# A change to a kernel

A Trainium2 kernel in raw Bass. Each change is traced through the code before it is run; then its result is given, and at the end why.

## The inputs

From the reference program:

~~~python
D_MODEL = 1024
BATCH = 1
SEQ = 1024
DEPTH = 2
CHUNK = 64
ROPE_THETA = 10000.0
NORM_EPS = 1e-6
M_HEADS = 4
M_DQK = 64
M_DV = 128
CONV_K = 4
S_QHEADS = 8
S_KVHEADS = 2
S_HD = 64
S_WINDOW = 128
C_HEADS = 8
C_Q_LORA = 384
C_KV_LORA = 256
C_NOPE = 128
C_ROPE = 64
C_DV = 128
Q_BLOCK = 128
M_QK_W = M_HEADS * M_DQK
M_V_W = M_HEADS * M_DV
S_Q_W = S_QHEADS * S_HD
S_KV_W = S_KVHEADS * S_HD
MIX_EVEN = M_V_W + S_Q_W
MIX_ODD = C_HEADS * C_DV
EVEN_WIDTHS = (M_QK_W, M_QK_W, M_V_W, M_V_W, 2 * M_HEADS, S_Q_W, S_KV_W, S_KV_W, MIX_EVEN)
E_IN = sum(EVEN_WIDTHS)
ODD_WIDTHS = (C_Q_LORA, C_KV_LORA, C_ROPE, MIX_ODD)
O_IN = sum(ODD_WIDTHS)
N_EVEN = (DEPTH + 1) // 2
N_ODD = DEPTH // 2
kernel_name = "hybrid_mlstm_swa_mla_stream"
_drawn_inputs = setup_inputs
def setup_inputs(seed: int = 0) -> dict:
    key = jax.random.key(seed)
    ks = jax.random.split(key, 20)
    nrm = jax.random.normal
    D = D_MODEL
    f_bias = 3.0 + 0.5 * nrm(ks[6], (N_EVEN, M_HEADS))
    i_bias = 0.1 * nrm(ks[7], (N_EVEN, M_HEADS))
    return {
        'x': nrm(ks[0], (BATCH, SEQ, D)),
        'c': nrm(ks[1], (BATCH, D)),
        'ada_w': nrm(ks[2], (DEPTH, D, 3 * D)) * D ** -0.5,
        'ada_b': 0.02 * nrm(ks[3], (DEPTH, 3 * D)),
        'norm_g': 1.0 + 0.1 * nrm(ks[4], (DEPTH, D)),
        'e_w_in': nrm(ks[5], (N_EVEN, D, E_IN)) * D ** -0.5,
        'e_conv_w': nrm(ks[8], (N_EVEN, CONV_K, 2 * M_QK_W)) * CONV_K ** -0.5,
        'e_gate_b': jnp.concatenate([i_bias, f_bias], axis=-1),
        'e_head_g': 1.0 + 0.1 * nrm(ks[9], (N_EVEN, M_V_W)),
        'e_sinks': 0.5 * nrm(ks[10], (N_EVEN, S_QHEADS)),
        'e_w_out': nrm(ks[11], (N_EVEN, MIX_EVEN, D)) * MIX_EVEN ** -0.5,
        'o_w_in': nrm(ks[12], (N_ODD, D, O_IN)) * D ** -0.5,
        'o_q_g': 1.0 + 0.1 * nrm(ks[13], (N_ODD, C_Q_LORA)),
        'o_kv_g': 1.0 + 0.1 * nrm(ks[14], (N_ODD, C_KV_LORA)),
        'o_w_uq': nrm(ks[15], (N_ODD, C_Q_LORA, C_HEADS * (C_NOPE + C_ROPE))) * C_Q_LORA ** -0.5,
        'o_w_ukv': nrm(ks[16], (N_ODD, C_KV_LORA, C_HEADS * (C_NOPE + C_DV))) * C_KV_LORA ** -0.5,
        'o_w_out': nrm(ks[17], (N_ODD, MIX_ODD, D)) * MIX_ODD ** -0.5,
        'final_g': 1.0 + 0.1 * nrm(ks[18], (D,)),
    }
def setup_inputs(seed=0):
    import zlib
    import numpy as np
    out = dict(_drawn_inputs(seed))
    spreads = {}
    factors = {'ada_b': 2.777, 'e_head_g': 2.852, 'e_sinks': 8.0, 'o_q_g': 8.0}
    for name, (base, spread) in spreads.items():
        noise = np.random.default_rng([zlib.crc32(name.encode()), seed]).standard_normal(out[name].shape)
        drawn = base * np.exp(spread * noise) if base else spread * noise
        out[name] = __import__('jax').numpy.asarray(drawn.astype(out[name].dtype))
    for name, factor in factors.items():
        out[name] = (out[name] * factor).astype(out[name].dtype)
    return out
~~~

## The kernel

This version passes the check below. Parts that the changes do not touch are left out, as marked.

~~~python
from contextlib import ExitStack
import concourse.bass as bass
from concourse import mybir
F32 = mybir.dt.float32
F32R = mybir.dt.float32r
BF16 = mybir.dt.bfloat16
I32 = mybir.dt.int32
ALU = mybir.AluOpType
ACT = mybir.ActivationFunctionType
AX = mybir.AxisListType.X
P = 128
S, D = 1024, 1024
T = S // P
KD = D // P
CW = 256
EPS = 1e-6
M_HEADS, M_DQK, M_DV, CONV_K = 4, 64, 128, 4
S_QH, S_KVH, S_HD = 8, 2, 64
S_G = S_QH // S_KVH
C_HEADS, C_QL, C_KVL, C_NOPE, C_ROPE, C_DV = 8, 384, 256, 128, 64, 128
KQ, KKV = C_QL // P, C_KVL // P
M_SCALE = M_DQK ** -0.5
S_SCALE = S_HD ** -0.5
C_SCALE = (C_NOPE + C_ROPE) ** -0.5
VW = M_DV + 2
E_Q, E_K, E_V, E_O, E_IF = 0, 256, 512, 1024, 1536
E_SQ, E_SK, E_SV, E_Z = 1544, 2056, 2184, 2312
O_CQ, O_CKV, O_KR, O_Z = 0, 384, 640, 704
CRW = 768
FLAT = 2112
NPSUM = 8
CPT = 4
SPLITS = ("kTE", "aqTE", "apTE", "yTE", "qrTE", "pqTE", "pkTE", "pvE", "mpTE", "cTE")
ACT_KINDS = frozenset(("csilu", "ws", "xsq", "hx", "kvgE", "rowsB", "aex", "cols", "mqkE", "silu", "mvE", "vsp", "mBE",
                       "hsq", "moE", "zE", "latE", "lsq", "mex") + SPLITS)
DVE_KINDS = frozenset(("ones", "adaA", "adaP", "adaE", "rs", "xh", "hx", "kvgE", "sqE", "pqE", "gTE", "rowsA", "rows", "asm",
# ... lines 37 to 60 left out
CHUNKS = chunks()
LAT_W = {0: CW, 1: CW, 2: 192}
def ada_part(l, c, q):
    return [("adaP", l, c, q)] if q else [("adaA", l, c)]
def with_ada(steps, *lc):
    part = len(steps) // 4
    out = steps[:2]
    for q in range(4):
        out += ada_part(*lc, q) + steps[2 + q * part:2 + (q + 1) * part]
    return out + steps[2 + 4 * part:] + [("adaM", *lc), ("adaE", *lc)]
def spread(a, b):
    out, n = [], 0
    for i, step in enumerate(a):
        out.append(step)
        while n < len(b) * (i + 1) // len(a):
            out.append(b[n])
            n += 1
    return out + b[n:]
def proj(kind, *key):
    out = []
    for i in range(T + 1):
        if i < T:
            out.append((kind, *key, i))
        if i >= 1:
            out.append((kind + "E", *key, i - 1))
    return out
def window_attention():
    units = [(i, g, ap) for i in range(T) for g in range(2) for ap in range(2)]
    at = {4: (0, 10), 10: (0, 11), 16: (1, 0), 22: (1, 1), 28: (1, 2)}
    n, o = len(units), []
    for t in range(n + 6):
        unit = lambda lag: [units[t - lag]] if 0 <= t - lag < n else []
        for u in unit(0):
            if u[1] == 0 and u[2] == 0:
                o += [("aqT", u[0])]
            if t == 0:
                o += [("aqTE", u[0])]
            o.append(("asc", *u))
        o += [("asm", *u) for u in unit(1)]
        o += [("aex", *u) for u in unit(1)]
        o += [("ano", *u) for u in unit(4)]
        for u in unit(2):
            o += [("apT", *u), ("apTE", *u)]
        o += [("apv", *u) for u in unit(3)]
        if t + 1 < n and units[t + 1][1:] == (0, 0):
            o += [("aqT", units[t + 1][0]), ("aqTE", units[t + 1][0])]
        for q in range(4):
            if t - q in at:
                o += ada_part(*at[t - q], q)
        if t - 4 in at:
            o += [("adaM", *at[t - 4]), ("adaE", *at[t - 4])]
    seen, out = set(), []
    for step in o:
        if step not in seen:
            out.append(step)
        seen.add(step)
    return out
def memory_cells(p):
    o = []
    for t in range(T + 2):
        if 1 <= t < T:
            o.append(("mC", p, t - 1))
        if t < T:
            o += [("vsp", p, t), ("mB", p, t)]
        if 1 <= t < T:
            o.append(("mCE", p, t - 1))
        if t < T - 1:
            o.append(("kN", p, t))
        if t < T:
            o.append(("mS", p, t))
        if 2 <= t <= T + 1:
            o.append(("mOE", p, t - 2))
        if 1 <= t <= T:
            o.append(("mO", p, t - 1))
        if t < T - 1:
            o.append(("kNE", p, t))
        if t < T:
            o += [("mBE", p, t), ("mSE", p, t)]
        if 2 <= t <= T + 1:
            o.append(("hsq", p, t - 2))
    return o + [("mfin", p)]
def memory_inputs(p):
    o = []
    for which in range(2):
        for half in range(2):
            o += [("mqk", p, which, half), ("mqkE", p, which, half)]
        o += [("conv", p, which), ("silu", p, which), ("qksp", p, which)]
    return o
def latent_attention():
    head = {}
    for h in range(C_HEADS):
        pre = []
        if h % 2 == 0:
            pre.append(("ql", h // 2))
            for half in range(2):
                pre += [("qrT", h // 2, half), ("qrTE", h // 2, half)]
        for what in ("pqT", "pkT"):
            for half in range(2):
                pre += [(what, h, half), (what + "E", h, half)]
        head[h] = pre
    units = [(h, i) for h in range(C_HEADS) for i in range(T)]
    n, o = len(units), []
    for t in range(n + 6):
        unit = lambda lag: [units[t - lag]] if 0 <= t - lag < n else []
        for h, i in unit(0):
            if i == 0:
                o += head[h]
            o += [("msc", h, i, b) for b in range(i // 4 + 1)]
        o += [("msm", *u) for u in unit(1)]
        o += [("mex", *u) for u in unit(1)]
        o += [("mno", *u) for u in unit(4)]
        for h, i in unit(2):
            for b in range(i // 4 + 1):
                o += [("mpT", h, i, b), ("mpTE", h, i, b)]
        for h, i in unit(3):
            if i == 0:
                for half in range(2):
                    o += [("pv", h, half), ("pvE", h, half)]
            o += [("mpv", h, i, b) for b in range(i // 4 + 1)]
    return o
def plan():
    o = []
    def norm(l, half):
        for i in range(4 * half, 4 * half + 4):
            o.append(("xsq", l, i))
        o.append(("rs", l, half))
        for i in range(4 * half, 4 * half + 4):
            o.append(("xh", l, i))
    def hidden(l):
        for half in range(2):
            for k in range(KD + 1):
                if k < KD:
                    o.append(("xT", l, k, half))
                if k:
                    o.append(("hx", l, k - 1, half))
    def out_layer(l):
        for half in range(2):
            for k in range(KD + 1):
                if k < KD:
                    o.append(("yT", l, k, half))
                if k:
                    o.append(("yTE", l, k - 1, half))
            for i in range(4 * half, 4 * half + 4):
                o.append(("xl", l + 2, i))
        for oc in range(4):
            o.extend(proj("po", l, oc))
    o += [("ones",), ("csilu",)]
    for c in range(8):
        for q in range(4):
            o += ada_part(0, c, q)
        if c:
            o += [("adaM", 0, c - 1), ("adaE", 0, c - 1)]
        if c == 2:
            norm(0, 0)
        if c == 5:
            norm(0, 1)
    o += [("adaM", 0, 7), ("adaE", 0, 7)]
    hidden(0)
    o += with_ada(proj("kvg"), 0, 8)
    for half in range(2):
        o += [("gT", half), ("gTE", half), ("kT", half), ("kTE", half)]
    o += with_ada(proj("sq", 0), 0, 9)
    o += [("rowsA",), ("rowsB",), ("rows",)]
    o += proj("sq", 1)
    o += window_attention()
    o += [("colsT",), ("colsE",), ("cols",)]
    o += memory_inputs(0)
    o += with_ada(proj("mv", 0), 1, 3)
    o += spread(memory_cells(0), proj("z", 0, 2) + with_ada(proj("z", 0, 3), 1, 4))
    o += [("mscale", 0, i) for i in range(T)]
    o += memory_inputs(1)
    o += with_ada(proj("mv", 1), 1, 5)
    o += spread(memory_cells(1), proj("mo", 0) + with_ada(proj("z", 0, 0), 1, 6))
    o += [("mscale", 1, i) for i in range(T)]
    o += with_ada(proj("mo", 1), 1, 7)
    o += proj("z", 0, 1)
    out_layer(0)
    for i in range(T):
        o.append(("xs", i))
    norm(1, 0)
    norm(1, 1)
    hidden(1)
    for c in range(3):
        o += with_ada(proj("lat", c), 1, 8 + c)
    for i in range(T):
        o.append(("lsq", i))
    o += with_ada(proj("z", 1, 0), 1, 11)
    o.append(("lrs",))
    o += spread(proj("z", 1, 1), [("lsc", i) for i in range(T)])
    for z in range(2, 4):
        o += proj("z", 1, z)
    for k in range(6):
        for half in range(2):
            o += [("cT", k, half), ("cTE", k, half)]
    for s in proj("pq"):
        o.append(s)
        if s[0] == "pqE":
            o.append(("qs", s[1]))
    o += latent_attention()
    out_layer(1)
    o.append(("fg",))
    for half in range(2):
        for i in range(4 * half, 4 * half + 4):
            o.append(("xsq", 2, i))
        o.append(("rs", 2, half))
        for i in range(4 * half, 4 * half + 4):
            o.append(("fin", 2, i))
    uses = {}
    for at, step in enumerate(o):
        if chunk_of(step) is not None:
            uses.setdefault(chunk_of(step), []).append(at)
    names = list(uses)
    ins = {uses[names[0]][0] - 40: [("ws", 0)]}
# ... lines 274 to 277 left out
        assert at <= uses[names[n]][0]
        ins.setdefault(at, []).append(("ws", n))
    final = []
    for at, step in enumerate(o):
        final += ins.get(at, []) + [step]
    stages = [s for s in final if s[0] in ("ws", "adaA")]
    out, n = [("wl", 0), ("wl", 1)] + [("xl", 0, i) for i in range(T)], 2
    for step in final:
        out.append(step)
        if step[0] in ("ws", "adaA") and n < len(stages):
            out.append(("wl", n))
            n += 1
    return out, names, stages
def chunk_of(s):
    k = s[0]
    if k == "kvg":
        return "kvg"
    if k in ("sq", "mqk", "mv", "mo", "lat"):
        return s[0], s[1]
    if k == "z":
        return "z", s[1], s[2]
    if k == "po":
        return "out", s[1], s[2]
    if k == "pq":
        return "uqr"
    if k in ("pqT", "pkT", "pv"):
        return "hp", s[1] // 2
    return None
BANKS = {"asc": (0, 1, 2), "aqT": (3, 4, 5), "apT": (3, 4, 5), "apv": (6, 7),
# ... lines 307 to 331 left out
def banks_of(step):
    if freeing(step) is None:
        return 0
    if step[0] in ("mS", "mO", "gT"):
        return 2
    if step[0] == "mpv":
        return 1 if step[3] == 0 else 0
    return 1
def trunk(nc, x, ada_w, ada_b, e_in, head_g, sinks, e_out, o_in, uq, ukv, o_out, final_g, columns, gate_b,
          rope, ident_in, small_in, out):
    order, chunk_names, stages = plan()
    nth, seen = {}, {}
    for s in order:
        nth[s] = seen.get(s[0], 0)
        seen[s[0]] = nth[s] + 1
    job, jobs = {}, []
    filled_at = {}
# ... lines 349 to 395 left out
    qr_dram = nc.dram_tensor("q_rot_scratch", (S, C_HEADS * C_ROPE), F32, kind="Internal").ap()
    x1_dram = nc.dram_tensor("x1_scratch", (S, D), F32, kind="Internal").ap()
    ctx = ExitStack()
    with ctx:
        def sb(name, shape, dt=F32, at=None):
            return (at or ctx).enter_context(nc.sbuf_tensor(name, shape, dt))
        def pair(name, shape, at=None):
            return sb(name + "_hi", shape, F32R, at), sb(name + "_lo", shape, F32R, at)
        bank = [ctx.enter_context(nc.psum_tensor(f"bank{b}", [P, 512], F32)) for b in range(NPSUM)]
        def sem(name):
            return ctx.enter_context(nc.semaphore(name))
        stage = [sb(f"stage{b}", [P, FLAT]) for b in range(2)]
        wsplit = [pair(f"w{b}", [P, FLAT]) for b in range(2)]
        rows = sb("rows", [P, 2, T, 512])
        bias_row = sb("ada_bias_row", [1, 2, CW])
        acc = sb("ada_acc", [P, 2, CW])
        gate_bc = sb("gate_bc", [P, D])
        ident = sb("ident", [P, P])
# ... lines 414 to 417 left out
        rope_sb = sb("rope_cs", [P, T, 2 * S_HD])
        cols_in = sb("columns", [P, 45])
# ... lines 420 to 436 left out
        hg = sb("head_g_bc", [P, M_HEADS * M_DV], F32, even)
        gate_b_col = sb("gate_bias_col", [M_HEADS, 2], F32, even)
        sink_bc = sb("sink_bc", [P, S_QH], F32, even)
# ... lines 440 to 451 left out
        qsT = pair("s_qT", [P, S_G, P], win)
# ... lines 453 to 475 left out
        craw = sb("c_rows", [P, T, CRW], F32, lat)
        lat.close()
        late = ExitStack()
        cT = pair("c_T", [P, 6, S], late)
        qrT = pair("c_qrT", [P, S], late)
# ... lines 481 to 484 left out
        cp = sb("c_probs", [P, 2, S], F32, late)
# ... lines 486 to 488 left out
        filled = sem("psum_filled")
        vector_done = {}
# ... lines 491 to 499 left out
        dve_step = sem("vector_step")
        act_step = sem("scalar_step")
        const_in = sem("constants_in")
        even_in = sem("even_constants_in")
# ... lines 504 to 512 left out
        def bank_of(*step, m=0):
            return bank[bank_no[job[step] + m]]
        def grow(n):
            return rows[0:M_HEADS, 0, 2 * n:2 * n + 2, :].rearrange("p t d -> p (t d)")
        kn = rows[:, 0, 6:8, :].rearrange("p t d -> p (t d)").rearrange("p (t d) -> p t d", d=P)
        def split_dst(step):
            k, r = step[0], step[1:]
            cols = lambda half: slice(512 * half, 512 * half + 512)
            if k == "kTE":
                return [a[:, cols(r[0])] for a in ksT]
            if k == "aqTE":
                return [a[:, :, :].rearrange("p a q -> p (a q)") for a in qsT]
            if k == "apTE":
                return [a[:, :, 0:2, :] if r[0] else a[:, :, 1:2, :] for a in spT[nth[step] % 2]]
            if k == "yTE":
                return [a[:, r[1], cols(r[2])] for a in hT]
            if k == "cTE":
                return [a[:, r[0], cols(r[1])] for a in cT]
            if k == "qrTE":
                return [a[:, cols(r[1])] for a in qrT]
            if k == "pqTE":
                return [a[:, cols(r[1])] for a in qmain]
            if k == "pkTE":
                return [a[:, cols(r[1])] for a in kT]
            if k == "pvE":
                return [vT[:, 4 * r[1]:4 * r[1] + 4, m, :] for m in range(2)]
            n = min(4, r[1] + 1 - 4 * r[2])
            return [a[:, 0:n, :].rearrange("p t d -> p (t d)") for a in cpT[nth[step] % CPT]]
        def shaped(b, step):
            if step[0] == "apTE":
                v = b[:, :].rearrange("p (j k q) -> p j k q", j=2, k=2)
                return v if step[1] else v[:, :, 1:2, :]
            if step[0] == "mpTE":
                return b[:, 0:P * min(4, step[2] + 1 - 4 * step[3])]
            if step[0] == "pvE":
                return b[:, :].rearrange("p (t d) -> p t d", d=P)
            return b[:, :]
        CONSTS = 16 * 4
        EVEN_CONSTS = 16 * 3
        block = ctx.enter_context(nc.Block())
        @block.sync
        def _(sp_eng):
            def const(dst, src, s_):
                sp_eng.dma_start(dst, src).then_inc(s_, 16)
            for step in order:
                k = step[0]
                if k == "xl":
# ... lines 560 to 562 left out
                    if l == 3:
                        sp_eng.wait_ge(filled, filled_at["yT", 1, KD - 1, i // 4])
                        sp_eng.wait_ge(x_out[i], 16)
                    src = x1_dram if l == 3 else x
                    sp_eng.dma_start(rows[:, :, i, :], src[i * P:(i + 1) * P, :].rearrange("p (a d) -> p a d", a=2))\
                        .then_inc(x_in[i], 16)
                    if l == 0 and i == 3:
                        const(cols_in[:, :], columns, const_in)
                        const(ident[:, :], ident_in, const_in)
                        const(rope_sb[:, :, :], rope.rearrange("(t p) c -> p t c", p=P), const_in)
                        const(gate_bc[:, 0:640], small_in, const_in)
                        const(hg[:, :], head_g.rearrange("a d -> (a d)").partition_broadcast(P), even_in)
                        const(sink_bc[:, :], sinks.rearrange("a d -> (a d)").partition_broadcast(P), even_in)
                        const(gate_b_col[:, :], gate_b, even_in)
                elif k == "wl":
                    n = step[1]
                    what = stages[n]
                    if n >= 2:
                        before = stages[n - 2]
                        if before[0] == "ws":
# ... lines 583 to 585 left out
                    buf = stage[n % 2]
                    if what[0] == "adaA":
                        _, l, cc = what
                        sp_eng.dma_start(buf[:, 0:KD * CW].rearrange("p (k w) -> p k w", k=KD),
# ... lines 590 to 600 left out
                elif k == "xs":
                    i = step[1]
                    sp_eng.wait_ge(vector_done["poE"], nth["poE", 0, 3, i] + 1)
                    sp_eng.dma_start(x1_dram[i * P:(i + 1) * P, :].rearrange("p (a d) -> p a d", a=2),
                                     rows[:, :, i, :]).then_inc(x_out[i], 16)
                elif k == "qs":
                    i = step[1]
                    sp_eng.wait_ge(vector_done["pqE"], nth["pqE", i] + 1)
                    sp_eng.dma_start(qr_dram[i * P:(i + 1) * P, :], cp[:, i % 2, 0:512]).then_inc(qrot_out[i % 2], 16)
                elif k == "ql":
# ... lines 611 to 614 left out
                    else:
                        sp_eng.wait_ge(filled, filled_at["qrT", a - 1, 1])
                    sp_eng.dma_start(qrow[:, :, :], qr_dram.rearrange("(t p) c -> p t c", p=P)[:, :, P * a:P * (a + 1)])\
                        .then_inc(qrot_in, 16)
# ... lines 619 to 622 left out
                elif k == "fg":
                    sp_eng.wait_ge(filled, filled_at["yT", 1, 0, 0])
                    sp_eng.dma_start(final_bc[:, :], final_g.partition_broadcast(P)).then_inc(final_in, 16)
            sp_eng.wait_ge(y_out, 16 * T)
        @block.gpsimd
        def _(pool):
            for step in order:
                if step[0] == "ws":
                    n = step[1]
                    size = max(b[0] + b[1] * b[2] for b in CHUNKS[chunk_names[n]])
                    pool.wait_ge(scalar_done[step[0]], nth[step] + 1)
                    nc.gpsimd.tensor_tensor(wsplit[n % 2][1][:, 0:size], stage[stage_no[step] % 2][:, 0:size],
                                            wsplit[n % 2][0][:, 0:size].bitcast(F32), ALU.subtract)\
                        .then_inc(split_done, 1)
                elif step[0] == "vsp":
                    _, p, i = step
                    pool.wait_ge(scalar_done[step[0]], nth[step] + 1)
                    nc.gpsimd.tensor_tensor(vm[i % 2][1][:, :, 0:M_DV],
                                            rows[:, 0, i, CW * p:CW * (p + 1)].rearrange("p (h d) -> p h d", h=2),
                                            vm[i % 2][0][:, :, 0:M_DV].bitcast(F32), ALU.subtract)\
                        .then_inc(v_split, 1)
        @block.tensor
        def _(pe):
            def start(step, m=0):
                n = job[step] + m
                if before_in_bank[n] is not None:
                    free, who = freeing(jobs[before_in_bank[n]])
                    if who == "dve":
                        pe.wait_ge(vector_done[free[0]], nth[free] + 1)
                    else:
                        pe.wait_ge(scalar_done[free[0]], nth[free] + 1)
                return bank[bank_no[n]]
            def mm3(o, a, b, at, bt, first, last, **kw):
                pe.matmul(o, a[0][at], b[0][bt], start=first, stop=False, **kw)
                pe.matmul(o, a[0][at], b[1][bt], start=False, stop=False, **kw)
                return pe.matmul(o, a[1][at], b[0][bt], start=False, stop=last, **kw)
            def mm_wide(wide, narrow, a, at, both, hi, first, last):
                pe.matmul(wide, a[0][at], both, start=first, stop=last, skip_group_check=True)
                return pe.matmul(narrow, a[1][at], hi, start=False, stop=last, skip_group_check=True)
            def weights(name):
                pe.wait_ge(split_done, chunk_no[name] + 1)
                return wsplit[chunk_no[name] % 2]
            def project(step, name, i, width):
                o = start(step)
                w = weights(name)
                for k in range(KD):
                    last = mm3(o[:, 0:width], hT, w, (slice(None), k, slice(i * P, (i + 1) * P)),
                               (slice(None), slice(k * width, (k + 1) * width)), k == 0, k == KD - 1)
                last.then_inc(filled, 1)
            def turn4(step, srcs, n=4):
                o = start(step)
                for j, src in enumerate(srcs):
                    if src is not None:
                        last = pe.transpose(o[:, j * P:(j + 1) * P], src, ident[:, :])
                last.then_inc(filled, 1)
            pe.wait_ge(const_in, CONSTS)
            pe.wait_ge(vector_done["ones"], nth["ones",] + 1)
            for step in order:
# ... lines 681 to 701 left out
                elif k == "gT":
                    half = r[0]
                    pe.wait_ge(scalar_done["kvgE"], nth["kvgE", 4 * half + 3] + 1)
                    for m in range(2):
                        o = start(step, m)
                        for ii in range(4):
                            last = pe.transpose(o[0:M_HEADS, ii * P:(ii + 1) * P],
                                                ifn[:, 4 * half + ii, M_HEADS * m:M_HEADS * (m + 1)], ident[:, :])
                        last.then_inc(filled, 1)
                elif k == "kT":
                    pe.wait_ge(vector_done["kvgE"], nth["kvgE", 4 * r[0] + 3] + 1)
                    turn4(step, [kn[:, i, :] for i in range(4 * r[0], 4 * r[0] + 4)])
                elif k == "aqT":
                    pe.wait_ge(vector_done["sqE"], nth["sqE", 1, r[0]] + 1)
                    turn4(step, [rows[:, 1, r[0], j * P:(j + 1) * P] for j in range(4)])
                elif k == "asc":
                    i, g, ap = r
                    pe.wait_ge(vector_done["aqTE"], nth["aqTE", i] + 1)
                    pe.wait_ge(vector_done["kTE"], nth["kTE", 1 if i > 3 else 0] + 1)
                    o = start(step)
                    part = slice(64 * g, 64 * g + 64)
                    lo_key, at = ((i - 1) * P, 0) if i else (0, P)
                    for j in range(2):
                        dst = o[:, 256 * j + at:256 * j + 256]
                        mm3(dst, qsT, ksT, (part, 2 * ap + j, slice(None)), (part, slice(lo_key, (i + 1) * P)), True, False)
                        last = pe.matmul(dst, mask_q[part, :], mask_k[part, at:256], start=False, stop=True)
                    last.then_inc(filled, 1)
                elif k == "apT":
                    i, g, ap = r
                    pe.wait_ge(scalar_done["aex"], nth["aex", i, g, ap] + 1)
                    u = nth["aex", i, g, ap] % 2
                    turn4(step, [sp[:, u, j // 2, (j % 2) * P:(j % 2 + 1) * P] if i or j % 2 else None for j in range(4)])
                elif k == "apv":
                    i, g, ap = r
                    pe.wait_ge(vector_done["apTE"], nth["apTE", i, g, ap] + 1)
                    pe.wait_ge(vector_done["kvgE"], nth["kvgE", i] + 1)
                    o = start(step)
# ... lines 739 to 747 left out
                elif k == "colsT":
                    pe.wait_ge(vector_done["rows"], nth["rows",] + 1)
                    o = start(step)
                    for q, src in enumerate((grow(0), negM[:, :], grow(2))):
# ... lines 752 to 770 left out
                elif k == "mB":
                    p, i = r
                    o = start(step)
                    if p == 0 and i == 0:
                        pe.wait_ge(vector_done["rows"], nth["rows",] + 1)
                    for j in range(2):
                        h = 2 * p + j
# ... lines 778 to 820 left out
                elif k == "yT":
# ... lines 822 to 824 left out
                    else:
                        pe.wait_ge(vector_done["mno"], nth["mno", C_HEADS - 1, T - 1] + 1)
                    turn4(step, [rows[:, kk // 4, i, (kk % 4) * P:(kk % 4 + 1) * P] for i in range(4 * half, 4 * half + 4)])
                elif k == "po":
                    l, oc, i = r
                    pe.wait_ge(vector_done["yTE"], nth["yTE", l, KD - 1, i // 4] + 1)
                    project(step, ("out", l, oc), i, CW)
                elif k == "lat":
                    cc, i = r
                    pe.wait_ge(vector_done["hx"], nth["hx", 1, KD - 1, i // 4] + 1)
                    project(step, ("lat", cc), i, LAT_W[cc])
                elif k == "cT":
                    kk, half = r
                    pe.wait_ge(vector_done["lsc"], nth["lsc", 4 * half + 3] + 1)
                    turn4(step, [craw[:, i, kk * P:(kk + 1) * P] for i in range(4 * half, 4 * half + 4)])
                elif k == "pq":
                    i = r[0]
                    pe.wait_ge(vector_done["cTE"], nth["cTE", 5, 1] + 1)
                    o = start(step)
                    w = weights("uqr")
                    for kk in range(KQ):
                        last = mm3(o[:, :], cT, w, (slice(None), kk, slice(i * P, (i + 1) * P)),
                                   (slice(None), slice(kk * 512, (kk + 1) * 512)), kk == 0, kk == KQ - 1)
                    last.then_inc(filled, 1)
                elif k == "qrT":
                    a, half = r
                    pe.wait_ge(qrot_in, 16 * (a + 1))
                    turn4(step, [qrow[:, i, :] for i in range(4 * half, 4 * half + 4)])
                elif k in ("pqT", "pkT"):
                    h, half = r
                    o = start(step)
                    w = weights(("hp", h // 2))
                    j, kts = h % 2, KQ if k == "pqT" else KKV
                    for kk in range(kts):
                        at = kk * 256 + P * j if k == "pqT" else 768 + kk * 512 + 256 * j
                        row = kk if k == "pqT" else KQ + kk
                        last = mm3(o[:, :], w, cT, (slice(None), slice(at, at + P)),
                                   (slice(None), row, slice(512 * half, 512 * half + 512)), kk == 0, kk == kts - 1)
                    last.then_inc(filled, 1)
                elif k == "pv":
                    h, half = r
                    o = start(step)
# ... lines 867 to 874 left out
                elif k == "msc":
                    h, i, b = r
                    pe.wait_ge(vector_done["pqTE"], nth["pqTE", h, i // 4] + 1)
                    pe.wait_ge(vector_done["pkTE"], nth["pkTE", h, i // 4] + 1)
                    pe.wait_ge(vector_done["qrTE"], nth["qrTE", h // 2, i // 4] + 1)
                    o = start(step)
                    nk = min(512, P * (i + 1) - 512 * b)
# ... lines 882 to 909 left out
        def _(act):
            steps_done = [0]
            def again(ins):
                steps_done[0] += 1
                ins.then_inc(act_step, 1)
                act.wait_ge(act_step, steps_done[0])
            act.wait_ge(const_in, CONSTS)
            before = None
            for step in order:
# ... lines 919 to 936 left out
                elif k == "xsq":
# ... lines 938 to 940 left out
                    else:
                        act.wait_ge(vector_done["poE"], nth["poE", l - 1, 3, i] + 1)
                    nc.scalar.activation(xhat[:, i, :].rearrange("p (a d) -> p a d", a=2), rows[:, :, i, :], ACT.Square,
                                         accum_out=ssq[:, i:i + 1]).then_inc(done, 1)
# ... lines 945 to 960 left out
                elif k in ("kTE", "aqTE", "apTE", "yTE", "qrTE", "pqTE", "pkTE", "pvE", "mpTE", "cTE"):
                    src = (k[:-1], *r)
                    act.wait_ge(filled, filled_at[src])
                    b = bank_of(*src)
                    hi = split_dst(step)[0]
                    if k == "aqTE" and r[0]:
                        act.wait_ge(filled, filled_at["asc", r[0] - 1, 1, 1])
                    if k == "apTE" and nth[step] >= 2:
                        act.wait_ge(filled, filled_at["apv", *order_at[k, nth[step] - 2][1:]])
                    if k == "mpTE" and nth[step] >= CPT:
                        act.wait_ge(filled, filled_at["mpv", *order_at[k, nth[step] - CPT][1:]])
                    scale = latg[:, r[0]:r[0] + 1] if k == "cTE" else 1.0
                    if k == "cTE":
                        act.wait_ge(vector_done["ones"], nth["ones",] + 1)
                    nc.scalar.activation(hi, shaped(b, step), ACT.Copy, scale=scale).then_inc(done, 1)
# ... lines 976 to 979 left out
                elif k == "aex":
                    i, g, ap = r
                    act.wait_ge(vector_done["asm"], nth["asm", *r] + 1)
                    act.wait_ge(filled, filled_at["asc", *r])
                    u = nth[step] % 2
                    st = sst[:, nth[step] % 6, :]
# ... lines 986 to 1090 left out
        def _(dve):
            steps_done = [0]
            def again(ins):
                steps_done[0] += 1
                ins.then_inc(dve_step, 1)
                dve.wait_ge(dve_step, steps_done[0])
            V = nc.vector
            def rotate(dst, src, i, n, done=None):
                cos = rope_sb[:, i:i + 1, 0:64].broadcast_to([P, n, 64])
                a = dtmp[:, 0:64 * n].rearrange("p (n d) -> p n d", d=64)
                b = tmp2[:, 0:64 * n].rearrange("p (n d) -> p n d", d=64)
                V.tensor_tensor(a, src, cos, ALU.mult)
                for m in range(2):
                    sin = rope_sb[:, i:i + 1, 64 + 32 * m:96 + 32 * m].broadcast_to([P, n, 32])
                    last = V.tensor_tensor(b[:, :, 32 * m:32 * m + 32], src[:, :, 32 * (1 - m):32 * (1 - m) + 32], sin, ALU.mult)
                again(last)
                ins = V.tensor_tensor(dst, a, b, ALU.add)
                if done:
                    ins.then_inc(done, 1)
                return ins
            def inverse_root(dst, v, n, done):
# ... lines 1112 to 1114 left out
                for it in range(3):
# ... lines 1116 to 1121 left out
                    else:
                        ins.then_inc(done, 1)
            dve.wait_ge(const_in, CONSTS)
            before = None
            for step in order:
# ... lines 1127 to 1138 left out
                elif k == "adaA":
# ... lines 1140 to 1150 left out
                    V.scalar_tensor_tensor(out=a, in0=w[:, 1, :], scalar=ccol[:, 1:2], in1=a,
                                           op0=ALU.mult, op1=ALU.add).then_inc(done, 1)
                elif k == "adaP":
                    l, cc, q = r
# ... lines 1155 to 1179 left out
                elif k == "rs":
                    l, half = r
                    at = slice(4 * half, 4 * half + 4)
                    dve.wait_ge(scalar_done["xsq"], nth["xsq", l, 4 * half + 3] + 1)
                    again(V.tensor_scalar(nt[:, 0, 0:4], ssq[:, at], 1.0 / D, EPS, ALU.mult, ALU.add))
                    inverse_root(rstd[:, at], nt[:, 0, 0:4], 4, done)
# ... lines 1186 to 1195 left out
                    again(V.tensor_copy(hT[0][:, kk, at], src[:, :]))
                    V.tensor_tensor(hT[1][:, kk, at], src[:, :], hT[0][:, kk, at].bitcast(F32), ALU.subtract)\
                        .then_inc(done, 1)
                elif k == "kvgE":
                    i = r[0]
                    dve.wait_ge(scalar_done[k], nth[step] + 1)
                    b = bank_of("kvg", i)
                    rotate(kn[:, i, :].rearrange("p (n d) -> p n d", d=64), b[:, 0:P].rearrange("p (n d) -> p n d", d=64), i, 2)
                    V.tensor_tensor(vs[:, i, :, 1, :], b[:, 128:256].rearrange("p (g d) -> p g d", g=2),
                                    vs[:, i, :, 0, :].bitcast(F32), ALU.subtract)\
                        .then_inc(done, 1)
                elif k == "sqE":
                    g, i = r
                    dve.wait_ge(filled, filled_at["sq", g, i])
                    b = bank_of("sq", g, i)
                    dst = rows[:, 1, i, :].rearrange("p (a q d) -> p a q d", q=2, d=64)[:, :, g, :]
                    rotate(dst, b[:, 0:CW].rearrange("p (n d) -> p n d", d=64), i, 4, done)
                elif k == "pqE":
# ... lines 1214 to 1218 left out
                    rotate(cp[:, i % 2, 0:512].rearrange("p (n d) -> p n d", d=64),
                           b[:, :].rearrange("p (n d) -> p n d", d=64), i, 8, done)
                elif k in ("kTE", "aqTE", "apTE", "yTE", "qrTE", "pqTE", "pkTE", "pvE", "mpTE", "cTE"):
                    dve.wait_ge(scalar_done[k], nth[step] + 1)
                    b = shaped(bank_of(k[:-1], *r), step)
                    hi, lo = split_dst(step)
                    if k == "cTE":
                        V.scalar_tensor_tensor(out=lo, in0=b, scalar=latg[:, r[0]:r[0] + 1], in1=hi.bitcast(F32),
                                               op0=ALU.mult, op1=ALU.subtract).then_inc(done, 1)
                    else:
                        V.tensor_tensor(lo, b, hi.bitcast(F32), ALU.subtract).then_inc(done, 1)
                elif k == "gTE":
                    half = r[0]
                    if half == 0:
                        dve.wait_ge(even_in, EVEN_CONSTS)
                    dve.wait_ge(filled, filled_at["gT", half])
                    for m in range(2):
                        ins = V.tensor_scalar(grow(m)[:, 512 * half:512 * half + 512],
                                              bank_of("gT", half, m=m)[0:M_HEADS, :], gate_b_col[:, m:m + 1], None, ALU.add)
                    ins.then_inc(done, 1)
                elif k == "rowsA":
# ... lines 1240 to 1256 left out
                elif k == "asm":
                    i, g, ap = r
                    dve.wait_ge(filled, filled_at["asc", *r])
                    at = 0 if i else P
                    st = sst[:, nth[step] % 6, :]
# ... lines 1262 to 1266 left out
                    V.tensor_scalar(st[:, 2:4], st[:, 0:2], -1.0, None, ALU.mult)
                    V.tensor_tensor(st[:, 4:6], sink_bc[:, head:head + 2], st[:, 0:2], ALU.subtract).then_inc(done, 1)
                elif k == "ano":
                    i, g, ap = r
# ... lines 1271 to 1416 left out
                elif k == "moE":
# ... lines 1418 to 1422 left out
                    V.scalar_tensor_tensor(out=y, in0=tmp[:, CW * par:CW * (par + 1)], scalar=1.0, in1=y,
                                           op0=ALU.add, op1=ALU.mult).then_inc(done, 1)
                elif k == "zE":
                    l, zc, i = r
# ... lines 1427 to 1434 left out
                elif k == "poE":
                    l, oc, i = r
                    dve.wait_ge(filled, filled_at["po", l, oc, i])
                    if oc == 0:
                        dve.wait_ge(x_in[i], 16 * (l + 2))
                        dve.wait_ge(vector_done["adaE"], nth["adaE", l, 11] + 1)
                    t = dtmp[:, CW * (nth[step] % 2):CW * (nth[step] % 2 + 1)]
                    again(V.tensor_tensor(t, bank_of("po", l, oc, i)[:, 0:CW], gate_bc[:, CW * oc:CW * (oc + 1)], ALU.mult))
                    y = rows[:, oc // 2, i, CW * (oc % 2):CW * (oc % 2 + 1)]
                    V.tensor_tensor(y, y, t, ALU.add).then_inc(done, 1)
                elif k == "lrs":
                    dve.wait_ge(scalar_done["lsq"], nth["lsq", T - 1] + 1)
# ... lines 1447 to 1495 left out
_INS = ["x", "ada_w", "ada_b", "e_w_in", "e_head_g", "e_sinks", "e_w_out", "o_w_in", "o_w_uq", "o_w_ukv", "o_w_out",
# ... lines 1497 to 1502 left out
    rope = np.concatenate([cos, cos, -sin, sin], axis=1).astype(np.float32)
# ... lines 1504 to 1514 left out
def kernel(**inputs):
# ... lines 1516 to 1528 left out
    for name, a in arrays.items():
        if name == "in_x":
            a = arrays[name] = a.reshape(S, D)
        args.append(nc.dram_tensor(name, a.shape, _mybir.dt.from_np(a.dtype), kind="ExternalInput").ap())
    args.append(nc.dram_tensor("out_0", (1, S, D), F32, kind="ExternalOutput").ap())
# ... lines 1534 to 1537 left out
~~~

## The check

Each version is built for the chip and then run in the instruction-level simulator with its race detector on. The run must end, and the outputs must be finite and agree with the reference within bounds. A version can fail by a data race, a semaphore race, a deadlock, NaN or inf, wrong values, a read of memory that it has not written, or a refusal by the build. The simulator fills memory that was never written with NaN and refuses most reads of bytes that still belong to an earlier tile. The race detector takes semaphore waits and drains, with what follows from them, as order. Queue order serves between TensorE's matmuls and transposes, except in the row-tile case below; on another engine it does not order a compute instruction's write after an earlier compute instruction's read, whatever the distance. It also counts as data races, when nothing orders them, two engines on one PSUM bank and 32-partition quadrant, reads included; two matmuls from different row tiles of one tiling mode into one bank and quadrant; and two Pool instructions in which different Q7 cores both read or both write the same 16 partitions, the cores being counted from each operand's start partition. A wait on an engine's compute instruction covers its earlier compute instructions. Most reads of SBUF or PSUM bytes last written under another tensor's name are refused, padding included.

## Change 1, to the kernel above

~~~diff
--- before.py
+++ after.py
@@ -85,16 +85,14 @@
             out.append((kind + "E", *key, i - 1))
     return out
 def window_attention():
-    units = [(i, g, ap) for i in range(T) for g in range(2) for ap in range(2)]
+    units = [(i, g, ap) for i in range(T) for ap in range(2) for g in range(2)]
     at = {4: (0, 10), 10: (0, 11), 16: (1, 0), 22: (1, 1), 28: (1, 2)}
     n, o = len(units), []
     for t in range(n + 6):
         unit = lambda lag: [units[t - lag]] if 0 <= t - lag < n else []
         for u in unit(0):
-            if u[1] == 0 and u[2] == 0:
-                o += [("aqT", u[0])]
             if t == 0:
-                o += [("aqTE", u[0])]
+                o += [("aqT", 0, 0), ("aqTE", 0, 0), ("aqT", 0, 1), ("aqTE", 0, 1)]
             o.append(("asc", *u))
         o += [("asm", *u) for u in unit(1)]
         o += [("aex", *u) for u in unit(1)]
@@ -102,19 +100,15 @@
         for u in unit(2):
             o += [("apT", *u), ("apTE", *u)]
         o += [("apv", *u) for u in unit(3)]
-        if t + 1 < n and units[t + 1][1:] == (0, 0):
-            o += [("aqT", units[t + 1][0]), ("aqTE", units[t + 1][0])]
+        for i, g, ap in unit(0):
+            if g == 1 and i < T - 1:
+                o += [("aqT", i + 1, ap), ("aqTE", i + 1, ap)]
         for q in range(4):
             if t - q in at:
                 o += ada_part(*at[t - q], q)
         if t - 4 in at:
             o += [("adaM", *at[t - 4]), ("adaE", *at[t - 4])]
-    seen, out = set(), []
-    for step in o:
-        if step not in seen:
-            out.append(step)
-        seen.add(step)
-    return out
+    return o
 def memory_cells(p):
     o = []
     for t in range(T + 2):
@@ -147,24 +141,25 @@
         o += [("conv", p, which), ("silu", p, which), ("qksp", p, which)]
     return o
 def latent_attention():
-    head = {}
-    for h in range(C_HEADS):
-        pre = []
-        if h % 2 == 0:
-            pre.append(("ql", h // 2))
-            for half in range(2):
-                pre += [("qrT", h // 2, half), ("qrTE", h // 2, half)]
-        for what in ("pqT", "pkT"):
-            for half in range(2):
-                pre += [(what, h, half), (what + "E", h, half)]
-        head[h] = pre
+    def turned(what, h, half):
+        return [(what, h, half), (what + "E", h, half)]
+    def early(h):
+        return ([("ql", h // 2)] + turned("qrT", h // 2, 0) if h % 2 == 0 else []) + turned("pqT", h, 0)
+    def late(h):
+        return ((turned("qrT", h // 2, 1) if h % 2 == 0 else []) + turned("pqT", h, 1)
+                + turned("pkT", h, 0) + turned("pkT", h, 1))
     units = [(h, i) for h in range(C_HEADS) for i in range(T)]
     n, o = len(units), []
     for t in range(n + 6):
         unit = lambda lag: [units[t - lag]] if 0 <= t - lag < n else []
         for h, i in unit(0):
             if i == 0:
-                o += head[h]
+                if h:
+                    o += late(h)
+                else:
+                    for what in ("pqT", "pkT", "pv"):
+                        o += turned(what, 0, 0) + turned(what, 0, 1)
+                    o += [("ql", 0)] + turned("qrT", 0, 0) + turned("qrT", 0, 1)
             o += [("msc", h, i, b) for b in range(i // 4 + 1)]
         o += [("msm", *u) for u in unit(1)]
         o += [("mex", *u) for u in unit(1)]
@@ -173,10 +168,13 @@
             for b in range(i // 4 + 1):
                 o += [("mpT", h, i, b), ("mpTE", h, i, b)]
         for h, i in unit(3):
-            if i == 0:
+            if i == 0 and h:
                 for half in range(2):
                     o += [("pv", h, half), ("pvE", h, half)]
             o += [("mpv", h, i, b) for b in range(i // 4 + 1)]
+        for h, i in unit(0):
+            if i == 5 and h + 1 < C_HEADS:
+                o += early(h + 1)
     return o
 def plan():
     o = []
@@ -186,6 +184,14 @@
         o.append(("rs", l, half))
         for i in range(4 * half, 4 * half + 4):
             o.append(("xh", l, i))
+    def last_norm(half):
+        for i in range(4 * half, 4 * half + 4):
+            o.append(("xsq", 2, i))
+        if half == 0:
+            o.append(("fg",))
+        o.append(("rs", 2, half))
+        for i in range(4 * half, 4 * half + 4):
+            o.append(("fin", 2, i))
     def hidden(l):
         for half in range(2):
             for k in range(KD + 1):
@@ -203,25 +209,32 @@
             for i in range(4 * half, 4 * half + 4):
                 o.append(("xl", l + 2, i))
         for oc in range(4):
-            o.extend(proj("po", l, oc))
+            for step in proj("po", l, oc):
+                o.append(step)
+                if step in (("poE", l, 3, 3), ("poE", l, 3, 7)):
+                    half = step[3] // 4
+                    if l == 0:
+                        o.extend(("xs", i) for i in range(4 * half, 4 * half + 4))
+                        norm(1, half)
+                    else:
+                        last_norm(half)
     o += [("ones",), ("csilu",)]
     for c in range(8):
         for q in range(4):
             o += ada_part(0, c, q)
         if c:
             o += [("adaM", 0, c - 1), ("adaE", 0, c - 1)]
-        if c == 2:
+        if c == 3:
             norm(0, 0)
-        if c == 5:
+        if c == 6:
             norm(0, 1)
     o += [("adaM", 0, 7), ("adaE", 0, 7)]
     hidden(0)
     o += with_ada(proj("kvg"), 0, 8)
     for half in range(2):
         o += [("gT", half), ("gTE", half), ("kT", half), ("kTE", half)]
-    o += with_ada(proj("sq", 0), 0, 9)
     o += [("rowsA",), ("rowsB",), ("rows",)]
-    o += proj("sq", 1)
+    o += with_ada(proj("sq", 0) + proj("sq", 1), 0, 9)
     o += window_attention()
     o += [("colsT",), ("colsE",), ("cols",)]
     o += memory_inputs(0)
@@ -235,10 +248,6 @@
     o += with_ada(proj("mo", 1), 1, 7)
     o += proj("z", 0, 1)
     out_layer(0)
-    for i in range(T):
-        o.append(("xs", i))
-    norm(1, 0)
-    norm(1, 1)
     hidden(1)
     for c in range(3):
         o += with_ada(proj("lat", c), 1, 8 + c)
@@ -249,22 +258,16 @@
     o += spread(proj("z", 1, 1), [("lsc", i) for i in range(T)])
     for z in range(2, 4):
         o += proj("z", 1, z)
-    for k in range(6):
+    for ks in (range(KQ), range(KQ, 6)):
         for half in range(2):
-            o += [("cT", k, half), ("cTE", k, half)]
+            for k in ks:
+                o += [("cT", k, half), ("cTE", k, half)]
     for s in proj("pq"):
         o.append(s)
         if s[0] == "pqE":
             o.append(("qs", s[1]))
     o += latent_attention()
     out_layer(1)
-    o.append(("fg",))
-    for half in range(2):
-        for i in range(4 * half, 4 * half + 4):
-            o.append(("xsq", 2, i))
-        o.append(("rs", 2, half))
-        for i in range(4 * half, 4 * half + 4):
-            o.append(("fin", 2, i))
     uses = {}
     for at, step in enumerate(o):
         if chunk_of(step) is not None:
@@ -281,11 +284,15 @@
     for at, step in enumerate(o):
         final += ins.get(at, []) + [step]
     stages = [s for s in final if s[0] in ("ws", "adaA")]
-    out, n = [("wl", 0), ("wl", 1)] + [("xl", 0, i) for i in range(T)], 2
+    out, n = [("wl", 0), ("cl", 0), ("wl", 1), ("xl", 0, 0), ("xl", 0, 1)], 2
     for step in final:
         out.append(step)
         if step[0] in ("ws", "adaA") and n < len(stages):
             out.append(("wl", n))
+            if n < 5:
+                out += [("xl", 0, 2 * n - 2), ("xl", 0, 2 * n - 1)]
+            if n == 4:
+                out.append(("cl", 1))
             n += 1
     return out, names, stages
 def chunk_of(s):
@@ -521,7 +528,7 @@
             if k == "kTE":
                 return [a[:, cols(r[0])] for a in ksT]
             if k == "aqTE":
-                return [a[:, :, :].rearrange("p a q -> p (a q)") for a in qsT]
+                return [a[:, 2 * r[1]:2 * r[1] + 2, :].rearrange("p a q -> p (a q)") for a in qsT]
             if k == "apTE":
                 return [a[:, :, 0:2, :] if r[0] else a[:, :, 1:2, :] for a in spT[nth[step] % 2]]
             if k == "yTE":
@@ -544,11 +551,13 @@
                 return v if step[1] else v[:, :, 1:2, :]
             if step[0] == "mpTE":
                 return b[:, 0:P * min(4, step[2] + 1 - 4 * step[3])]
+            if step[0] == "aqTE":
+                return b[:, 0:2 * P]
             if step[0] == "pvE":
                 return b[:, :].rearrange("p (t d) -> p t d", d=P)
             return b[:, :]
-        CONSTS = 16 * 4
-        EVEN_CONSTS = 16 * 3
+        CONSTS = 16 * 3
+        EVEN_CONSTS = 16 * 4
         block = ctx.enter_context(nc.Block())
         @block.sync
         def _(sp_eng):
@@ -566,14 +575,15 @@
                     src = x1_dram if l == 3 else x
                     sp_eng.dma_start(rows[:, :, i, :], src[i * P:(i + 1) * P, :].rearrange("p (a d) -> p a d", a=2))\
                         .then_inc(x_in[i], 16)
-                    if l == 0 and i == 3:
-                        const(cols_in[:, :], columns, const_in)
-                        const(ident[:, :], ident_in, const_in)
-                        const(rope_sb[:, :, :], rope.rearrange("(t p) c -> p t c", p=P), const_in)
-                        const(gate_bc[:, 0:640], small_in, const_in)
-                        const(hg[:, :], head_g.rearrange("a d -> (a d)").partition_broadcast(P), even_in)
-                        const(sink_bc[:, :], sinks.rearrange("a d -> (a d)").partition_broadcast(P), even_in)
-                        const(gate_b_col[:, :], gate_b, even_in)
+                elif step == ("cl", 0):
+                    const(cols_in[:, :], columns, const_in)
+                    const(gate_bc[:, 0:640], small_in, const_in)
+                    const(ident[:, :], ident_in, const_in)
+                elif step == ("cl", 1):
+                    const(rope_sb[:, :, :], rope.rearrange("(t p) c -> p t c", p=P), even_in)
+                    const(hg[:, :], head_g.rearrange("a d -> (a d)").partition_broadcast(P), even_in)
+                    const(sink_bc[:, :], sinks.rearrange("a d -> (a d)").partition_broadcast(P), even_in)
+                    const(gate_b_col[:, :], gate_b, even_in)
                 elif k == "wl":
                     n = step[1]
                     what = stages[n]
@@ -713,10 +723,10 @@
                     turn4(step, [kn[:, i, :] for i in range(4 * r[0], 4 * r[0] + 4)])
                 elif k == "aqT":
                     pe.wait_ge(vector_done["sqE"], nth["sqE", 1, r[0]] + 1)
-                    turn4(step, [rows[:, 1, r[0], j * P:(j + 1) * P] for j in range(4)])
+                    turn4(step, [rows[:, 1, r[0], j * P:(j + 1) * P] for j in (2 * r[1], 2 * r[1] + 1)])
                 elif k == "asc":
                     i, g, ap = r
-                    pe.wait_ge(vector_done["aqTE"], nth["aqTE", i] + 1)
+                    pe.wait_ge(vector_done["aqTE"], nth["aqTE", i, ap] + 1)
                     pe.wait_ge(vector_done["kTE"], nth["kTE", 1 if i > 3 else 0] + 1)
                     o = start(step)
                     part = slice(64 * g, 64 * g + 64)
@@ -839,7 +849,7 @@
                     turn4(step, [craw[:, i, kk * P:(kk + 1) * P] for i in range(4 * half, 4 * half + 4)])
                 elif k == "pq":
                     i = r[0]
-                    pe.wait_ge(vector_done["cTE"], nth["cTE", 5, 1] + 1)
+                    pe.wait_ge(vector_done["cTE"], nth["cTE", KQ - 1, i // 4] + 1)
                     o = start(step)
                     w = weights("uqr")
                     for kk in range(KQ):
@@ -854,6 +864,7 @@
                     h, half = r
                     o = start(step)
                     w = weights(("hp", h // 2))
+                    pe.wait_ge(vector_done["cTE"], nth["cTE", 5, 1] + 1)
                     j, kts = h % 2, KQ if k == "pqT" else KKV
                     for kk in range(kts):
                         at = kk * 256 + P * j if k == "pqT" else 768 + kk * 512 + 256 * j
@@ -964,7 +975,7 @@
                     b = bank_of(*src)
                     hi = split_dst(step)[0]
                     if k == "aqTE" and r[0]:
-                        act.wait_ge(filled, filled_at["asc", r[0] - 1, 1, 1])
+                        act.wait_ge(filled, filled_at["asc", r[0] - 1, 1, r[1]])
                     if k == "apTE" and nth[step] >= 2:
                         act.wait_ge(filled, filled_at["apv", *order_at[k, nth[step] - 2][1:]])
                     if k == "mpTE" and nth[step] >= CPT:
@@ -1199,6 +1210,8 @@
                 elif k == "kvgE":
                     i = r[0]
                     dve.wait_ge(scalar_done[k], nth[step] + 1)
+                    if i == 0:
+                        dve.wait_ge(even_in, EVEN_CONSTS)
                     b = bank_of("kvg", i)
                     rotate(kn[:, i, :].rearrange("p (n d) -> p n d", d=64), b[:, 0:P].rearrange("p (n d) -> p n d", d=64), i, 2)
                     V.tensor_tensor(vs[:, i, :, 1, :], b[:, 128:256].rearrange("p (g d) -> p g d", g=2),
@@ -1229,8 +1242,6 @@
                         V.tensor_tensor(lo, b, hi.bitcast(F32), ALU.subtract).then_inc(done, 1)
                 elif k == "gTE":
                     half = r[0]
-                    if half == 0:
-                        dve.wait_ge(even_in, EVEN_CONSTS)
                     dve.wait_ge(filled, filled_at["gT", half])
                     for m in range(2):
                         ins = V.tensor_scalar(grow(m)[:, 512 * half:512 * half + 512],
~~~

### Trace

1. Hunks, in order.
 - `window_attention`: units become (i, ap, g). `aqT`/`aqTE` gain an `ap` index, and the next block's turn follows the `g == 1` unit.
 - `latent_attention`: `early(h+1)` comes at unit (h, 5), `late(h)` at (h, 0). For head 0, `pv` moves ahead of all units.
 - `plan`: `xs`, `norm(1, half)` and `last_norm(half)` move inside the `po` projection. Layer-0 norms move to c = 3 and 6. `rowsA`/`rowsB`/`rows` move before both `sq`. `cT` order is by k group.
 - Load order: `xl` is spread over `wl` 2..4, with new steps `cl` 0 and 1.
 - `split_dst`/`shaped`: half-width `aqTE`.
 - `CONSTS` becomes 48 and `EVEN_CONSTS` 64, since `rope_sb` moves to `even_in`.
 - Waits: `asc`, `pq`, `pqT`/`pkT` and ACT `aqTE` change. The `even_in` wait moves from `gTE` to `kvgE`.

2. Window turn, shapes. `turn4` receives two sources, j = 0, 1, and writes `o[:, 0:256]`. `shaped` reads `b[:, 0:2 * P]`, 256 columns. `split_dst` gives `a[:, 2*ap:2*ap+2, :]` flattened to 256. For ap = 1 the sources are row blocks 2 and 3, landing in qsT slots 2 and 3. `asc` reads slot `2 * ap + j`, the same slots. No unwritten bank column is read.

3. Does `aqTE(i+1, ap)` overwrite qsT slots still being read? Readers of slots 2ap, 2ap+1 for block i are `asc(i,0,ap)` and then `asc(i,1,ap)`. ACT waits `filled_at["asc", r[0] - 1, 1, r[1]]`, which is the later one. The order list at i = 0 is asc(0,0,0), asc(0,1,0), aqT(1,0), asc(0,0,1), asc(0,1,1), aqT(1,1). The DVE low half follows ACT through `scalar_done[k]`. `asc(1,0,0)` waits `nth["aqTE", 1, 0]`. At t = 0 both halves are turned first. At i = 7 the guard `i < T - 1` stops it. The old deduplication is not needed, because each aqT name appears once. Overwrite and read are both ordered.

4. Could the turn wait on a bank whose release comes later on the same engines? `aqT` and `apT` use banks (3, 4, 5), each followed at once by its E step. `asc` has 0..2 and `apv` 6, 7. At trip t, `asc` jobs t and t-1 may be unreleased, but they are in other banks. No cycle. Row tiles 0 and 64 now alternate by unit in `asc`. Each unit has its own bank, and reuse goes through `start`'s wait on the release, so two row tiles never meet unordered in one bank.

5. Does `ano` overwrite query rows before they are turned? `aqT(i,·)` is issued during block i-1. `ano(i,...)` comes four units after `asc(i,...)`, and follows `apv`, later on PE than that turn. The Trainium skill states that matmuls complete in program order. The `sst` ring of 6 and the `sp` ring of 2 go by `nth`, so the permuted order leaves their distances alone.

6. Latent early turn: `pqT(h+1,0)` is issued after `msc(h,5,·)`, and `pqTE` writes `qmain` columns 0:512. `msc(h,i)` takes query block i, so its gates use `i // 4`. Blocks 0..3 need half 0, and 6, 7 need half 1. ACT waits for the `pqT` fill, which on PE follows msc(h,0..5). Half 1 and kT are rewritten in `late(h+1)`, after `msc(h,7,·)`. `qrTE(a+1, 0)` is the same with h odd. Closed for the operands.

7. `qrow`: `ql(a)` waits `filled_at["qrT", a - 1, 1]`, issued in `late(2a-2)`, well before unit (2a-1, 5). `qrT` waits `16 * (a + 1)`. For a = 0 the wait is left out. ql(0) now follows the head-0 projections, which do not need qrow.

8. Weights: `pqT(2,0)` is now the first use of ("hp", 1), at (1, 5). The last use of ("hp", 0) is `pv(1,1)`, at the trip where unit(3) = (1, 0), which is unit(0) = (1, 3). Chunk uses stay in order. The insertion lines of `plan` are partly left out, but the assertion `at <= uses[names[n]][0]` is printed. The pqT/pkT bank set is left out too. Before the change these turns ran with an `mpv` and an `msc` unreleased at a head's start. At (h, 5) the same kinds are unreleased, the long rows adding msc jobs in their own rotation. Nothing printed shows a clash, though this stays a residual risk.

9. `cT` order: k 0..2 half 0, k 0..2 half 1, then k 3..5 likewise. nth of (2,0) is 2, of (2,1) is 5, of (5,1) is 11. `pq(i)` reads rows kk 0..2 at block i, so `nth["cTE", KQ - 1, i // 4]` covers exactly those. `pqT`, `pkT`, the later `pv` and `msc` together need all twelve. The new wait on (5,1) stands before the pqT/pkT matmuls, and `pv` follows them on PE. `pq` may run earlier relative to `cTE` 3..5, but every `cT` read of `craw` precedes `pq` on PE, and pqE writes from the `pq` result. Closed.

10. Constants. `const_in` now takes cols_in, small and ident: 3 × 16 = 48 = `CONSTS`. `even_in` takes rope, hg, sinks and gate bias: 64. Who reads rope first? `rotate` in `kvgE(0)`, behind the new wait. `sqE` and `pqE` follow on DVE, as do `gTE` and `asm`. Both waits want the full total, so no partial count can satisfy them.

11. Loads: SP order is wl0, cl0, wl1, x0, x1, then n = 2: x2, x3; n = 3: x4, x5; n = 4: x6, x7, cl1. All eight are issued. wl4 needs stage 2 consumed, an adaA of c = 2. norm(0,0) at c = 3 needs x0..x3, behind wl2 only; norm(0,1) at c = 6 needs x4..x7, behind wl4. DVE reaches those consumptions before blocking on the norm, so there is no loop through SP. ("ws", 0) sits 40 steps before kvg: 32 of `hidden`, 8 back to adaA 7, after both norms.

12. Norms inside `po`. `xsq(1,i)` waits `nth["poE", l - 1, 3, i]`; half 0 is placed after poE(0,3,3), half 1 after (0,3,7). `rs` takes its own four `ssq` columns. poE(0,3,4..7) touches other rows. PE has no need of the norm to finish `po`, so DVE waiting for ACT ends. hT is next rewritten in `hidden(1)`. `xs` waits per row and only reads. `xl` 3 still waits `x_out[i]`. `fg` keeps its wait on yT(1,0,0) and precedes its `fin` users. xhat's placement is left out; for `norm(1)` its earlier readers finish before layer 0's projections.

13. `rows*` before `sq`: `grow` uses rows[0:4, 0, 0:6], kn rows[:, 0, 6:8], while `sqE` writes rows[:, 1]. They are disjoint. `rowsA` still follows `gTE`. For the ada interleave, 34 steps give part 8, and slices 2..34 cover all of them.

14. Weighing: no printed line yields a fault. The riskiest new access is `pqTE(h+1,0)` into `qmain` while head h still runs; issue after `msc(h,5)` with the fill wait closes it. The left-out bank table and insertion positions keep some doubt. The forecast is a pass.

Verdict before the run: it passes the check (chance of passing: 80 in 100).

### Result

The version passed the check.

## Why change 1 passed

A near version failed with a data race:

~~~text
RaceCondition: Single-core race (core 0)
WRITE(c_probs) without proper synchronization with prior op READ(c_rows) which is PE instruction #5882, but this WRITE is only synchronized with PE instructions through #5849.
Prior Instruction I-7442 :  PE Matmult out=[dt.float32@bank6_set+128:[[512, 128], [1, 128]]] in=[dt.float32@ident_set:[[128, 128], [1, 128]], dt.float32@c_rows_set+4224:[[6144, 128], [1, 128]]] start_tensor_calc=True stop_tensor_calc=True is_transpose=True tile_size=(128, 128) tile_position=(0, 0) 
[cut]
~~~

From that version to this one:

~~~diff
--- before.py
+++ after.py
@@ -259,12 +259,12 @@
     for z in range(2, 4):
         o += proj("z", 1, z)
-    turned = [[("cT", k, half), ("cTE", k, half)] for ks in (range(KQ), range(KQ, 6)) for half in range(2) for k in ks]
-    o += sum(turned[0:2 * KQ], [])
-    rotated = []
+    for ks in (range(KQ), range(KQ, 6)):
+        for half in range(2):
+            for k in ks:
+                o += [("cT", k, half), ("cTE", k, half)]
     for s in proj("pq"):
-        rotated.append(s)
+        o.append(s)
         if s[0] == "pqE":
-            rotated.append(("qs", s[1]))
-    o += spread(rotated, sum(turned[2 * KQ:], []))
+            o.append(("qs", s[1]))
     o += latent_attention()
     out_layer(1)
~~~

The tightest place is the memory of the raw latent rows. `craw` is allocated in `lat`, `lat.close()` follows, and `cp` is allocated in `late`, so `c_probs` may reuse `c_rows` bytes; the message confirms that it does. `pqE` rotates into `cp[:, i % 2, 0:512]`, while every `cT` transposes from `craw`.

The loop `for ks in (range(KQ), range(KQ, 6))` appends all twelve `cT`/`cTE` pairs before `for s in proj("pq")`. Every transpose therefore precedes every `pq` on PE. A wait on a `pq` fill also covers earlier PE instructions, by the check's rule that a wait covers an engine's earlier ones. The weaker `pq` wait on `nth["cTE", KQ - 1, i // 4]` is then enough for its operands.

The near version kept six pairs ahead and used `spread(rotated, ...)` to place the other 12 steps among 24 `pq`/`pqE`/`qs` steps. Its message shows a `c_probs` write synchronized through #5849 against PE #5882. Offset 4224 is 5 × 768 + 3 × 128, and `bank6` +128 is the second block: `cT(3, 1)`, block 5. The cut message does not name the writer; `pqE` is likely.

On a chip. No chip run of this version is shown, and a pass in the simulator leaves that open.

The trace in hindsight. The forecast was right. Step 9 decided it: "every `cT` read of `craw` precedes `pq` on PE" is the order that the near version broke. `pqE`'s own wait is on left-out lines.

Step 13 is false in "34 steps give part 8": `proj` gives 16 steps, two give 32. The part is still 8, and the last slice simply ends at 32.

Step 7 is false in "issued in `late(2a-2)`" for a = 1: `late(0)` is never called, and the head-0 branch issues that `qrT`. The wait still holds.

Step 8 rested on the unprinted bank table and insertion lines, steps 5 and 12 partly on left-out lines (`ano`, `xhat`). The pass settles these doubts for the simulator. Step 14 ranked `qmain` above the `c_rows` reuse.

To carry over. When an interleave moves producers past a consumer's wait, check also the buffers that share freed memory: a fill wait protects the old bytes only if all their readers come earlier on that engine or that engine had waited for them before the fill.
